# A change to a kernel

A Trainium2 kernel in raw Bass. Each change is traced through the code before it is run; then its result is given, and at the end why.

## The inputs

From the reference program:

~~~python
D_MODEL = 2048
BATCH = 1
SEQ = 256
DEPTH = 1
N_Q_HEADS = 16
N_KV_HEADS = 4
Q_GROUP = N_Q_HEADS // N_KV_HEADS
HEAD_DIM = 128
WINDOW = 128
BLOCK = 128
ATTN_WIDTH = N_Q_HEADS * HEAD_DIM
KV_WIDTH = N_KV_HEADS * HEAD_DIM
SSM_WIDTH = D_MODEL // 2
SSM_GROUP = 16
SSM_GROUPS = SSM_WIDTH // SSM_GROUP
SSM_STATE = 64
DT_MIN = 1e-3
DT_MAX = 1e-1
PEER_HEADS = 8
N_KEYS = 128
N_EXPERTS = N_KEYS * N_KEYS
PEER_QDIM = 256
PEER_HALF = PEER_QDIM // 2
PEER_TOPK = 16
PEER_TOKEN_BLOCK = 128
RMS_EPS = 1e-6
IN_WIDTH = ATTN_WIDTH + 2 * KV_WIDTH + SSM_WIDTH + 2 * D_MODEL
IN_SPLITS = (ATTN_WIDTH, ATTN_WIDTH + KV_WIDTH, ATTN_WIDTH + 2 * KV_WIDTH,
             ATTN_WIDTH + 2 * KV_WIDTH + SSM_WIDTH,
             ATTN_WIDTH + 2 * KV_WIDTH + SSM_WIDTH + D_MODEL)
DEPTH_2 = 2
N_MIXERS = 2
N_LAYERS_A = (DEPTH_2 + 1) // 2
N_LAYERS_B = DEPTH_2 // 2
DSA_PATTERNS = ((128, 1), (512, 4), (2048, 16))
DSA_GROUPS = len(DSA_PATTERNS)
DSA_HEADS = 16
DSA_HEAD_DIM = 128
def setup_inputs(seed=0):
    out = dict(first_inputs(seed))
    for name, value in second_inputs(seed + 1).items():
        if name != "x":
            out[name + "_2"] = value
    return out
def setup_inputs(seed=0):
    import zlib
    import numpy as np
    out = dict(_drawn_inputs(seed))
    spreads = {}
    factors = {'mix_norm_g': 4.53,
     'q_norm_g': 8.0,
     'k_norm_g': 8.0,
     'attn_sink': 5.259,
     'ssm_a_re': 8.0,
     'ssm_b_re': 3.217,
     'ssm_b_im': 3.179,
     'ssm_c_re': 3.21,
     'ssm_c_im': 3.207,
     'ffn_norm_g': 3.057,
     'mla_q_norm_2': 8.0,
     'mla_kv_norm_2': 8.0,
     'ln_g_2': 3.99,
     'ln_b_2': 3.876}
    for name, (base, spread) in spreads.items():
        noise = np.random.default_rng([zlib.crc32(name.encode()), seed]).standard_normal(out[name].shape)
        drawn = base * np.exp(spread * noise) if base else spread * noise
        out[name] = __import__('jax').numpy.asarray(drawn.astype(out[name].dtype))
    for name, factor in factors.items():
        out[name] = (out[name] * factor).astype(out[name].dtype)
    return out
~~~

## The kernel

This version passes the check below. Parts that the changes do not touch are left out, as marked.

~~~python
from contextlib import ExitStack
import numpy as np
import concourse.bass as bass
from concourse import mybir
F32 = mybir.dt.float32
F32R = mybir.dt.float32r
I32 = mybir.dt.int32
U32 = mybir.dt.uint32
ALU = mybir.AluOpType
ACT = mybir.ActivationFunctionType
AX_X = mybir.AxisListType.X
ds = bass.ds
P = 128
SEQ = 256
NT = SEQ // P
D = 2048
KT = D // P
NC = 512
PK = 2
PARTS = KT // PK
RING = 4
HEADS = 16
HD = 128
QUAD = NC // HD
# ... lines 25 to 28 left out
SSM_C = 16
# ... lines 30 to 33 left out
CHUNKS = SEQ // CHUNK
POWERS = CHUNK + 1
PADDED = POWERS + 1
SSM_COLS = CHUNK * 2 * SSM_C
# ... lines 38 to 40 left out
NKEYS = 128
# ... lines 42 to 44 left out
QR = 512
# ... lines 46 to 66 left out
ROWS = 4
NVEC = 42
# ... lines 69 to 73 left out
        at, n = CONST[name]
# ... lines 75 to 90 left out
def after(n, lead=0):
    return n + 1 + lead
W_U, W_G, W_K, W_V, W_Q, W_GLU, W_O, W_OUT, W_PQ = 0, 2, 10, 11, 12, 16, 20, 24, 28
W_DSA = 32
# ... lines 95 to 102 stand in the diff
X_IN, X_U, X_B = 0, (8, 10), tuple(12 + B_TURNS * k for k in range(SSM_KT))
X_K = 16 + B_TURNS * (SSM_KT - 1)
X_Q, X_MER, X_H2, X_PQ = X_K + 2, X_K + 10, X_K + 18, X_K + 26
X_DSA_IN = X_PQ + 3 * 4
# ... lines 107 to 110 left out
FULL = (NC,) * PARTS
L_YS, L_AO, L_DO, L_MO = 0, 4, 12, 20
R_IN, R_MER, R_H2, R_DSA, R_MLA, R_CQ = 0, 8, 16, 24, 32, 40
H_A, H_D, H_M = 0, HEADS, 2 * HEADS
S_A, S_D, S_M = 0, HEADS, HEADS + NG * HEADS
A_GLU, A_O, A_OUT = PARTS * (W_GLU - W_V), PARTS * (W_O - W_V), PARTS * (W_OUT - W_V)
A_END = A_OUT + PARTS * 4
# ... lines 118 to 141 left out
def a_place(u):
    return (u + PARTS // 2) % PARTS
# ... lines 144 to 162 left out
PAIR_SLABS = 5
# ... lines 164 to 173 left out
    cols = []
# ... lines 175 to 178 left out
        for kind, which in PAIR_ORDER:
# ... lines 180 to 193 left out
UQ_W = 2 * (HD + ROPE_B)
# ... lines 195 to 222 left out
        at = M_PART["z", i, PARTS - 1] + 2
# ... lines 224 to 246 left out
    at = 0
# ... lines 248 to 264 left out
        self.tensor, self.at, self.end = tensor, start, end
    def take(self, *shape):
        n = int(np.prod(shape))
        v = self.tensor[:, self.at:self.at + n]
        self.at += n
        assert self.at <= self.end, (self.at, self.end)
        if len(shape) > 1:
            names = " ".join("abcde"[:len(shape)])
            v = v.rearrange(f"p ({names}) -> p {names}", **dict(zip("abcde", shape)))
        return v
def program(nc, I, out, table, stream, wide, narrow, latent, early, matrices):
    ctx = ExitStack()
    with ctx:
        WIDTH = 53208 - 2 * RING * PK * NC - 2 * KT * SEQ
        ROUNDED = WIDTH - 2 * (2 * QR // P) * SEQ - 2 * HEADS * SEQ
        with nc.sbuf_tensor("arena_below", [P, ROUNDED], F32):
            with nc.sbuf_tensor("arena_rounded", [P, WIDTH - ROUNDED], F32R) as same:
                pass
        arena = ctx.enter_context(nc.sbuf_tensor("arena", [P, WIDTH], F32))
        w_hi = ctx.enter_context(nc.sbuf_tensor("weights_high", [P, RING, PK, NC], F32R))
        w_lo = ctx.enter_context(nc.sbuf_tensor("weights_low", [P, RING, PK, NC], F32R))
        XH = ctx.enter_context(nc.sbuf_tensor("input_high", [P, KT, SEQ], F32R))
        XL = ctx.enter_context(nc.sbuf_tensor("input_low", [P, KT, SEQ], F32R))
        PS = ctx.enter_context(nc.psum_tensor("products", [P, 8, NC], F32))
        TURN_BANK, SCORE_BANK, P_BANK, O_BANK = 4, 4, 6, 7
        KEY_BANKS = (6, 0, 0, 0)
        def sem(name):
            return ctx.enter_context(nc.semaphore(name))
        cols = Columns(arena, 0, WIDTH)
        const = cols.take(N_CONST)
        ring = cols.take(RING, PK, NC)
        X = cols.take(NT, D)
        early_in = cols.take(NVEC + PAIRS)
        vec = early_in[:, 0:NVEC]
        small = Columns(arena, cols.at, cols.at + 170)
        eps_rms, eps_ln, half_pi = small.take(1), small.take(1), small.take(1)
        full_sq, full_root, full_inv = small.take(NT), small.take(NT), small.take(NT)
# ... lines 302 to 304 left out
        ln_stats = sinks.rearrange("p a h -> p (a h)").rearrange("p (t n s) -> p t n s", t=NT, n=4)
        ln_moments = head_sq[:, 0:2 * NT].rearrange("p (t a) -> p t a", a=2)
# ... lines 307 to 317 left out
        cols = Columns(arena, phase, WIDTH)
# ... lines 319 to 332 left out
        QT = cols.take(2, QUAD, SEQ)
        PA = cols.take(2, NT, SEQ)
# ... lines 335 to 337 left out
        cols = Columns(arena, shared, WIDTH)
        BP = cols.take(UNITS, 2, CHUNK, 2, SSM_C)
        BT = cols.take(2, UNITS, P)
# ... lines 341 to 354 left out
        in_x = Columns(X.rearrange("p t d -> p (t d)"), 0, NT * D)
        bc = in_x.take(2, 2, 2, UNITS, SSM_C)
        taps_of = [bc[:, k].rearrange("p m r u c -> p (m r u c)").rearrange("p (q n) -> p q n", q=4) for k in range(2)]
        turn_t = in_x.take(4, UNITS, CHUNKS)
# ... lines 359 to 367 stand in the diff
        KK = cols.take(QUAD, NKEYS)
        key_scores = cols.take(NT, QUAD, NKEYS)
        key_left = cols.take(NT, QUAD, NKEYS)
        pairs = key_left.rearrange("p t h k -> p (t h k)").rearrange("p (m k) -> p m k", m=NT * 2)
        pairs_left = key_scores.rearrange("p t h k -> p (t h k)").rearrange("p (m k) -> p m k", m=NT * 2)
        top_v = cols.take(NT * QUAD, TOPK)
        top_i = cols.take(NT * QUAD, TOPK).bitcast(U32)
        top_f = cols.take(NT * QUAD, TOPK)
# ... lines 376 to 385 left out
        gates = cols.take(PEER_H // 2 * NT * 2, TOPK)
        acts = cols.take(2, TOPK)
# ... lines 388 to 393 stand in the diff
        causal = masks[:, NG * NT * SEQ:(NG + 1) * NT * SEQ].rearrange("p (t k) -> p t k", t=NT)
        norm = masks[:, (NG + 1) * NT * SEQ:]
# ... lines 396 to 404 left out
        QKD = cols.take(2, NG, 2, SEQ)
        VD = cols.take(2, NG, NT, HD)
        ZD = cols.take(2, SEQ)
        PD = cols.take(NT, NG * SEQ)
# ... lines 409 to 413 left out
        cols = Columns(arena, second, WIDTH)
        kpe_rows = cols.take(NT, 2, ROPE_B)
        KPE = cols.take(2, SEQ)
        QM, QPM, KM = cols.take(2, 2, SEQ), cols.take(2, SEQ), cols.take(2, 2, SEQ)
        qpe_rows = cols.take(2, NT, 2, ROPE_B)
        VM = cols.take(2, NT, 2, HD)
        PM = cols.take(2, NT, SEQ)
# ... lines 421 to 423 left out
        cols = Columns(arena, ROUNDED, WIDTH)
        CH, CL = cols.take(2 * QR // P, SEQ), cols.take(2 * QR // P, SEQ)
        ZM = cols.take(HEADS, SEQ)
        cols = Columns(same, 0, WIDTH - ROUNDED)
        CHR, CLR = cols.take(2 * QR // P, SEQ), cols.take(2 * QR // P, SEQ)
# ... lines 429 to 434 left out
        part_in = [sem(f"part_in{s}") for s in range(RING)]
        hi_made = sem("hi_made")
        lo_made = sem("lo_made")
        parts_used = sem("parts_used")
        turned_hi = sem("turned_hi")
        lhs_hi, lhs_lo = sem("lhs_hi"), sem("lhs_lo")
        evac = [sem("evac_even"), sem("evac_odd")]
        turn_ready = sem("turn_ready")
        turned = sem("turned")
# ... lines 444 to 446 left out
        roots = sem("roots")
        row_scales = sem("row_scales")
# ... lines 449 to 463 left out
        out_done = sem("out_done")
        gain_in, keys_in = sem("gain_in"), sem("keys_in")
# ... lines 466 to 471 stand in the diff
        weights_ready, diag_ready, sums_read = sem("weights_ready"), sem("diag_ready"), sem("sums_read")
        dots_ready, dots_gelu, x2_ready = sem("dots_ready"), sem("dots_gelu"), sem("x2_ready")
# ... lines 474 to 481 left out
        def fill(sp, w, lead, sources, parts=range(PARTS)):
            for u in parts:
                if PARTS * w + u >= RING:
                    sp.wait_ge(lo_made, PARTS * w + u - RING + 1 + PARTS * lead)
                sp.dma_start(ring[:, u % RING, :, 0:sources[u].shape[-1]], sources[u]).then_inc(part_in[u % RING], 16)
        def parts_of(weights, col, width=NC):
            v = weights.rearrange("(s k p) n -> s p k n", k=PK, p=P)
            return [v[s, :, :, ds(col, width)] for s in range(v.shape[0])]
        def bank(b):
            return 2 * (b % 2)
        def split_hi(act, w, lead, parts, widths=FULL):
            for u in parts:
                act.wait_ge(part_in[u % RING], 16 * (PARTS // RING * w + u // RING + 1) + 16 * (PARTS // RING) * lead)
                if PARTS * w + u >= RING:
                    act.wait_ge(parts_used, PARTS * w + u - RING + 1 + PARTS * lead)
                at = slice(0, widths[u])
                nc.scalar.activation(w_hi[:, u % RING, :, at], ring[:, u % RING, :, at], ACT.Copy).then_inc(hi_made, 1)
# ... lines 499 to 501 left out
        def split_lo(eng, ops, w, lead, parts, widths=FULL):
            for u in parts:
                eng.wait_ge(hi_made, PARTS * w + u + 1 + PARTS * lead)
                at = slice(0, widths[u])
                ops.tensor_tensor(w_lo[:, u % RING, :, at], ring[:, u % RING, :, at],
                                  w_hi[:, u % RING, :, at].bitcast(F32), op=ALU.subtract).then_inc(lo_made, 1)
        def lhs_split_hi(act, src, pairs, to=0):
            for u in pairs:
                nc.scalar.activation(XH[:, 2 * (to + u):2 * (to + u) + 2], src[:, 2 * u:2 * u + 2], ACT.Copy)\
                    .then_inc(lhs_hi, 1)
        def lhs_split_lo(dve, first, src, n_pairs, to=0):
            for u in range(n_pairs) if isinstance(n_pairs, int) else n_pairs:
                dve.wait_ge(lhs_hi, first + u + 1)
                at = slice(2 * (to + u), 2 * (to + u) + 2)
# ... lines 516 to 522 stand in the diff
                    continue
                if j == 0 and b >= 2:
                    pe.wait_ge(evac[b % 2], 2 * (b // 2) + b_lead)
                if need is not None:
                    pe.wait_ge(lhs_lo, need + j + 1)
                if turned_at is not None:
                    pe.wait_ge(turned, after(turned_at + j))
# ... lines 530 to 536 stand in the diff
                            mm = nc.tensor.matmul(PS[:, bank(b) + t, 0:width], x[:, x0 + n, at], y, start=n == 0 and m == 0,
                                                  stop=n == len(parts) * PK - 1 and m == 2)
                if NT - 1 in tiles:
                    mm.then_inc(parts_used, 1)
            return mm
        def made(eng, w, lead=0, part=PARTS - 1):
            eng.wait_ge(parts_used, PARTS * w + part + 1 + PARTS * lead)
        def moved(eng, b, lead=0):
            eng.wait_ge(evac[b % 2], 2 * (b // 2) + 2 + lead)
        def turn(pe, x, lead, blocks, need=None):
            if x >= 2:
                pe.wait_ge(turned, (x - 1 if need is None else need) + lead)
                if blocks[0].shape[1] != P:
                    pe.sem_inc(apart["pe"], 1)
            at = 0
            for b in blocks:
                k, n = b.shape
                nt = nc.tensor.transpose(PS[0:n, TURN_BANK + x % 2, at:at + k], b, ident[0:k, 0:k])
                at += k
            nt.then_inc(turn_ready, 1)
        def take_turn(act, x, lead, dst, gain=None):
            act.wait_ge(turn_ready, after(x, lead))
            b = TURN_BANK + x % 2
            for k in range(2):
# ... lines 561 to 571 stand in the diff
            if u % 2 == 0:
                pe.wait_ge(x_quarter_in[u // 2], 16)
            if u >= 4:
                pe.wait_ge(turned, after(X_IN + u - 4))
            for k in range(2):
                for t in range(NT):
                    at = (NT * k + t) * P
                    nt = nc.tensor.transpose(PS[:, start_bank(u), at:at + P], X[:, t, (2 * u + k) * P:(2 * u + k + 1) * P], ident)
            nt.then_inc(turn_ready, 1)
        def start_turn_hi(act, u):
            act.wait_ge(turn_ready, after(X_IN + u))
            for k in range(2):
                mv = nc.scalar.activation(XH[:, 2 * u + k], PS[:, start_bank(u), k * SEQ:(k + 1) * SEQ], ACT.Copy,
                                          scale=vec[:, 2 * u + k:2 * u + k + 1])
            mv.then_inc(turned_hi, 1)
        def start_turn_lo(dve, u):
            dve.wait_ge(turned_hi, R_IN + u + 1)
            for k in range(2):
                mv = nc.vector.scalar_tensor_tensor(out=XL[:, 2 * u + k], in0=PS[:, start_bank(u), k * SEQ:(k + 1) * SEQ],
# ... lines 591 to 608 left out
        def leave(act, dst, b, func):
            for t in range(NT):
                mv = nc.scalar.activation(dst[:, t], PS[:, bank(b) + t], func, scale=full_inv[:, t:t + 1])
            mv.then_inc(evac[b % 2], 2)
        def head_roots_of(act, b, w, w_lead, scr):
            made(act, w, w_lead)
            for t in range(NT):
                for h in range(QUAD):
                    nc.scalar.activation(scr[:, t, h * HD:(h + 1) * HD], PS[:, bank(b) + t, h * HD:(h + 1) * HD],
                                         ACT.Square, scale=full_inv[:, t:t + 1],
                                         accum_out=head_sq[:, t * QUAD + h:t * QUAD + h + 1])
            act.drain()
            nc.scalar.activation(head_root, head_sq, ACT.Sqrt, scale=1.0 / HD, bias=eps_rms).then_inc(head_roots, 1)
        def scale_heads(dve, b, n_use, lead, dst):
# ... lines 623 to 628 left out
            nc.vector.tensor_tensor(
# ... lines 630 to 632 left out
                op=ALU.mult).then_inc(evac[b % 2], 2)
        def o_bank(kind, h):
            return PS[:, O_BANK, (h % 2) * SEQ:(h % 2 + 1) * SEQ]
        A_TURN_BANK, A_SCORE_BANK = 4, 5
        def a_part(pe, a):
            slab, u = W_V + a // PARTS, a % PARTS
            if a < A_GLU:
                product(pe, slab - W_V + B_V, 0, slab, 0, range(PARTS), part_range=[u])
            elif a < A_O:
                b = B_GLU + 2 * (slab - W_GLU)
                if u < PARTS // 2:
                    product(pe, b, 0, slab, 0, range(0, PARTS // 2), L_YS, part_range=[u])
                else:
                    product(pe, b + 1, 0, slab, 0, range(PARTS // 2, PARTS), part_range=[u - PARTS // 2])
            else:
# ... lines 648 to 657 stand in the diff
                    pe.wait_ge(p_ready, after(H_A + h))
                    pe.wait_ge(pt_ready, 1 + h)
                    if h == 0:
# ... lines 661 to 665 left out
                if k == A_LAST:
                    i, col = h // QUAD, (h % 2) * SEQ
# ... lines 668 to 672 left out
                    for kk in range(NT):
                        mm = nc.tensor.matmul(PS[:, O_BANK, col:col + SEQ], v_rows[:, kk, i * HD:(i + 1) * HD],
                                              PTA[:, h % 2, kk * SEQ:(kk + 1) * SEQ], start=kk == 0, stop=kk == NT - 1)
                    mm.then_inc(pv_made, 1)
            for h, k in a_heads(a):
                if k == 0:
# ... lines 679 to 683 left out
                    for t in range(NT):
                        mm = nc.tensor.matmul(PS[:, A_SCORE_BANK, t * SEQ:(t + 1) * SEQ], QT[:, i % 2, c, t * P:(t + 1) * P],
                                              KTA[:, i], start=True, stop=True)
                    mm.then_inc(score_made, 1)
            j = a_turn(a)
            if j is not None:
# ... lines 690 to 692 left out
                pe.wait_ge(turned, after(X_K + j - 1))
# ... lines 694 to 697 left out
                nt.then_inc(turn_ready, 1)
            u = a_late_turn(a, A_OUT)
            if u is not None:
                pe.wait_ge(merged, 1 + u // 2 + 1)
                pe.wait_ge(score_read, 1 + HEADS)
# ... lines 703 to 712 stand in the diff
                    act.wait_ge(p_turned, 1 + after(h))
                    act.wait_ge(pv_made, 1 + max(h - 1, 0))
                    nc.scalar.activation(PTA[:, h % 2], PS[:, P_BANK], ACT.Copy).then_inc(pt_ready, 1)
                if k == A_LAST:
                    act.wait_ge(pv_made, 1 + after(h))
                    nc.scalar.activation(YT[:, h], o_bank("A", h), ACT.Copy).then_inc(o_read, 1)
            j = a_turn(a)
            if j is not None:
# ... lines 721 to 723 left out
                act.wait_ge(turn_ready, after(X_K + j))
                if i >= 2:
                    act.wait_ge(score_made, QUAD * (i - 1))
                nc.scalar.activation(dst[:, 2 * u:2 * u + 2], PS[:, A_TURN_BANK].rearrange("p (k t) -> p k t", k=2), ACT.Copy,
                                     scale=gain).then_inc(turned, 1)
            for h, k in a_heads(a):
                if k == 1:
                    act.wait_ge(bias_ready, after(H_A + h))
                    for t in range(NT):
                        nc.scalar.activation(sink_exp[:, h % 2, t:t + 1], sinks[:, 1, h:h + 1], ACT.Exp,
                                             bias=exp_bias[:, h % 2, t:t + 1])
                    for t in range(NT):
                        e = nc.scalar.activation(PA[:, h % 2, t], PA[:, h % 2, t], ACT.Exp, scale=SCALE_A,
                                                 bias=exp_bias[:, h % 2, t:t + 1], accum_out=exp_sum[:, h % 2, t:t + 1])
# ... lines 738 to 762 left out
            if 0 <= i < 4 and m == PARTS // 2:
                made(act, W_GLU + i, 0, PARTS // 2 - 1)
                wait_from(act, gated, i)
                nc.scalar.activation(gate_rows[:, 0], PS[:, bank(0):bank(0) + 2], ACT.Sigmoid).then_inc(evac[0], 2)
            u = a_late_turn(a, A_OUT)
            if u is not None:
                x, to = X_MER + u, 2 * a_place(u)
                made(act, W_O + 3, 0, u)
                act.wait_ge(turn_ready, after(x))
                for k in range(2):
                    mv = nc.scalar.activation(XH[:, to + k], PS[:, TURN_BANK + x % 2, k * SEQ:(k + 1) * SEQ], ACT.Copy)
# ... lines 774 to 790 stand in the diff
            i, m = divmod(a - 2 * PARTS, PARTS)
            for h, k in a_heads(a):
                if k == 1:
# ... lines 794 to 796 left out
                    nc.vector.reciprocal(exp_inv[:, h % 2], exp_sum[:, h % 2])
# ... lines 798 to 801 left out
            if 0 <= i < QUADS and m == 0:
                if i == 0:
                    ys_here(dve)
                if i >= 2:
                    dve.wait_ge(turn_ready, after(X_Q + 2 * (i - 2) + 1))
                scale_heads(dve, B_Q + i, 1, i, rows[:, i % 2])
            for h, k in a_heads(a):
                if k == 0:
                    dve.wait_ge(score_made, after(S_A + h))
                    dve.wait_ge(p_turned, 1 + max(h - 1, 0))
                    for t in range(NT):
                        mv = nc.vector.scalar_tensor_tensor(out=PA[:, h % 2, t], in0=dist[:, t], scalar=sinks[:, 0, h:h + 1],
# ... lines 814 to 842 left out
            if 1 <= i <= 4 and m == 0:
# ... lines 844 to 846 left out
                nc.vector.tensor_tensor(gate_rows[:, 0], PS[:, bank(b):bank(b) + 2], GA[:, :, at], op=ALU.mult)\
                    .then_inc(evac[b % 2], 2)
# ... lines 849 to 851 left out
            if u is not None:
                x, to = X_MER + u, 2 * a_place(u)
                dve.wait_ge(turned_hi, R_MER + u + 1)
                for k in range(2):
                    mv = nc.vector.tensor_tensor(XL[:, to + k], PS[:, TURN_BANK + x % 2, k * SEQ:(k + 1) * SEQ],
                                                 XH[:, to + k].bitcast(F32), op=ALU.subtract)
                mv.then_inc(turned, 1)
            i, m = divmod(a - A_OUT, PARTS)
            if 1 <= i <= 4 and m == 0:
                b, at = B_OUT + i - 1, slice((i - 1) * NC, i * NC)
                if i == 1:
# ... lines 863 to 877 stand in the diff
            p, m = divmod(n, PAIR_PARTS)
            if p < DSA_PAIRS and 20 <= m:
# ... lines 880 to 883 left out
        D_TURN_BANK, D_SCORE_BANK = 4, 5
        D_BLOCKS = ((0, 0), (0, 1), (1, 1))
        def head_pe(pe, hh, k):
            p, head, buf = hh // 2, H_D + hh, hh % 2
            slab = B_DSA + PAIR_SLABS * p
            xs = X_DSA + PAIR_TURNS * p + (4 if buf else 0)
            if k < NG:
                s = S_D + NG * hh + k
                pe.wait_ge(turned, after(X_DSA + PAIR_TURNS * p + ((0, 1, 2), (4, 5, 6))[buf][k]))
                pe.wait_ge(score_read, 1 + s)
                at = 0
                for t in range(NT):
                    seen = (t + 1) * P
                    mm = nc.tensor.matmul(PS[:, D_SCORE_BANK, at:at + seen], QKD[:, buf, k, 0, t * P:(t + 1) * P],
# ... lines 898 to 923 left out
        def head_dve(dve, hh, k):
            p, head, buf = hh // 2, H_D + hh, hh % 2
            par2 = head % 2
            if 1 <= k <= NG:
# ... lines 928 to 933 left out
                for t in range(NT):
                    seen = (t + 1) * P
                    mv = nc.vector.tensor_tensor(PD[:, t, g * seen:(g + 1) * seen], PS[:, D_SCORE_BANK, at:at + seen],
# ... lines 937 to 958 left out
                nc.vector.tensor_tensor(YD[:, hh], o_bank("D", hh), ZD[:, buf], op=ALU.mult).then_inc(o_read, 1)
# ... lines 960 to 1083 left out
        M_TURN_BANK, M_SCORE_BANK = 4, 5
# ... lines 1085 to 1090 left out
        def mla_emptied(eng, kind, i, so_far=2):
# ... lines 1092 to 1400 left out
        def rope(dve, src, dst, cos, sin, half, signal=None, amount=0, w=None):
# ... lines 1402 to 1456 left out
        def slab_moments(dve, n, tiles=range(NT)):
            dve.drain()
            for t in tiles:
                nc.vector.bn_stats(out=ln_stats[:, t, n], in_=X[:, t, n * NC:(n + 1) * NC])
# ... lines 1461 to 1468 left out
        def sqrt_table(act):
            nc.scalar.activation(spare, eps_ln, ACT.Sqrt)
# ... lines 1471 to 1621 left out
        SUM_BANKS = (2, 3, 6, 7)
# ... lines 1623 to 1660 left out
        def add_row(dve, h, n):
# ... lines 1662 to 1664 left out
            nc.vector.scalar_tensor_tensor(out=X[:, 1], in0=row_place("up", h, n), scalar=weights[:, h % 2, n:n + 1],
                                           in1=X[:, 1], op0=ALU.mult, op1=ALU.add).then_inc(up_added, 1)
            dve.drain()
        def add_sums(dve, j):
            dve.wait_ge(up_used, up_count(2 * j + 1, TOPK - 1) + 1)
            for q in range(4):
                at = slice(q * NC, (q + 1) * NC)
                a = nc.vector.tensor_tensor(X[:, j % 2, at], PS[:, SUM_BANKS[q]], X[:, j % 2, at], op=ALU.add)
                if j == ROW_HEADS // 2 - 1:
                    a.then_inc(x2_ready, 1)
            if j < ROW_HEADS // 2 - 1:
                a.then_inc(sums_read, 1)
        def sum_row(pe, h, n):
# ... lines 1678 to 1684 stand in the diff
            row_here(pe, "up", h, n)
            row = row_place("up", h, n)
            pe.wait_ge(diag_ready, d + 1)
            last = h % 2 and (n == TOPK - 1 or by_dve(h, n + 1) and n == TOPK - 2)
            for q in range(4):
                mm = nc.tensor.matmul(PS[:, SUM_BANKS[q]], diag[:, d % ROWS], row[:, q * NC:(q + 1) * NC],
                                      start=h % 2 == 0 and n == 0, stop=bool(last))
            mm.then_inc(up_used, 1)
# ... lines 1693 to 1695 left out
        def spread_weight(act, h, n):
# ... lines 1697 to 1699 left out
            if d >= ROWS:
                act.wait_ge(up_used, d - ROWS + 1)
            nc.scalar.activation(diag[:, d % ROWS], ident, ACT.Copy, scale=weights[:, h % 2, n:n + 1]).then_inc(diag_ready, 1)
# ... lines 1703 to 1780 left out
        def rows_dve(dve, h, n):
# ... lines 1782 to 1784 left out
            if r is not None:
                if r == 2 and i == 0:
                    dve.wait_ge(lo_made, PARTS * (W_PQ + r))
                if i < RING:
                    split_lo(dve, nc.vector, W_PQ + r, 0, [i])
                if i in (6, 8, 10, 12):
                    split_lo(dve, nc.vector, W_PQ + r, 0, [RING + (i - 6) // 2])
                if r == 3 and i in (20, 22, 24, 26):
                    split_lo(dve, nc.vector, W_DSA, 0, [(i - 20) // 2])
# ... lines 1794 to 1798 left out
            if h == ROW_HEADS - 1 and n == 2:
                dve.wait_ge(pos_in, 16)
# ... lines 1801 to 1808 stand in the diff
        def turn_queries(pe, r, u):
            if u == 0:
                moved(pe, B_PQ[r])
            turn(pe, X_PQ + 3 * r + 1 + u, 0, [q_rows[:, t, k * P:(k + 1) * P] for k in (2 * u, 2 * u + 1) for t in range(NT)])
        def score_keys(pe, r):
            pe.wait_ge(turned, after(X_PQ + 3 * r + 2))
            if r == 1:
                pe.wait_ge(key_scores_in, 2)
            for t in range(NT):
                for h in range(QUAD):
                    mm = nc.tensor.matmul(PS[:, KEY_BANKS[r] + t, h * NKEYS:(h + 1) * NKEYS],
                                          QK[:, h, t * P:(t + 1) * P], KK[:, h], start=True, stop=True)
                mm.then_inc(key_scores_made, 1)
        def load_keys(act, r):
            for s, name in enumerate(("peer_sub_keys_1", "peer_sub_keys_2")):
                act.dma_start(key_rows.rearrange("p (h s) d -> p s h d", s=2)[:, s],
                              I[name][0].rearrange("h k d -> k h d")[:, 2 * r:2 * r + 2]).then_inc(keys_in, 16)
        def take_keys(act, r):
            x = X_PQ + 3 * r
            if r:
                act.wait_ge(key_scores_made, 2 * r)
            act.wait_ge(turn_ready, after(x))
            nc.scalar.activation(KK.rearrange("p h k -> p (h k)"), PS[:, TURN_BANK + x % 2], ACT.Copy).then_inc(turned, 1)
        def take_query_rows(act, r):
            made(act, W_PQ + r)
            b = B_PQ[r]
# ... lines 1835 to 1841 stand in the diff
                act.wait_ge(key_scores_made, 2 * r + t + 1)
                nc.scalar.activation(key_scores[:, t].rearrange("p h k -> p (h k)"), PS[:, KEY_BANKS[r] + t], ACT.Copy)\
                    .then_inc(key_scores_in, 1)
        def take_gates(act, chosen):
            _, m0, m1 = CHOSEN[chosen]
            act.wait_ge(gate_args, chosen + 1)
            nc.scalar.activation(gate_e[:, m0:m1], gate_e[:, m0:m1], ACT.Exp).then_inc(gate_exps, 1)
        TURNS_HI, TURNS_LO, TURNS, DECAY = range(PARS)
        SSM_TURN_BANK, BU_BANK, TAP_BANK, Y_BANK = 4, 5, 6, 7
# ... lines 1851 to 1858 left out
        def wait_from(eng, s, n):
            if n > 0:
                eng.wait_ge(s, n)
# ... lines 1862 to 2313 left out
        def _(sp):
# ... lines 2315 to 2358 left out
            for q in range(4):
                at = slice(q * NC, (q + 1) * NC)
                sp.wait_ge(ln_done, PARTS + q + 1)
                sp.dma_start(out[0].rearrange("(t p) d -> p t d", p=P)[:, :, at], X[:, :, at]).then_inc(out_done, 16)
            sp.wait_ge(out_done, 64)
        @block.gpsimd
        def _(pool):
            for started in from_one:
                pool.sem_inc(started, 1)
            def rounds(w, n):
                with pool.Fori(0, n) as i:
                    split_lo(pool, nc.gpsimd, w, i, range(PARTS))
# ... lines 2371 to 2374 left out
            for n in range(-PARTS, SSM_SLOTS):
                if n == -1:
                    pool.wait_ge(par_ready, 3)
                    nc.gpsimd.memset(padded, 0.0).then_inc(zeroed, 1)
# ... lines 2379 to 2386 stand in the diff
                load_row(pool, kind, h, n)
            pool.wait_ge(lo_made, PARTS * (W_DSA + 1))
            rounds(W_DSA + 1, QUADS * DSA_ROUNDS + 3)
# ... lines 2390 to 2392 left out
        def _(act):
# ... lines 2394 to 2411 left out
            for n in range(-PARTS, SSM_SLOTS):
                w, u = ssm_part(n + RING)
                split_hi(act, w, 0, [u])
                ssm_act(act, n)
            finish_y(act, SSM_KT - 1)
            for a in range(A_OUT + PARTS // 2):
                hi_part(act, PARTS * W_V + a + RING)
                a_act(act, a)
            act.dma_start(gain_all, I["ffn_norm_g"].to_broadcast([P, D])).then_inc(gain_in, 16)
# ... lines 2421 to 2444 stand in the diff
                    if not by_dve(h, n):
                        spread_weight(act, h, n)
# ... lines 2447 to 2487 left out
        def _(dve):
# ... lines 2489 to 2499 left out
            for u in range(RING):
                split_lo(dve, nc.vector, W_U + 1, 0, [u])
                if u == 1:
                    dve.wait_ge(roots, 1)
                    nc.vector.reciprocal(full_inv, full_root).then_inc(row_scales, 1)
# ... lines 2505 to 2510 left out
            for n in range(-PARTS, SSM_SLOTS):
                ssm_dve(dve, n)
                split_lo(dve, nc.vector, *ssm_part_of(n + RING))
# ... lines 2514 to 2534 stand in the diff
                if h and h % 2 == 0:
                    add_sums(dve, h // 2 - 1)
                weigh_head(dve, h)
                for n in range(TOPK):
                    if h + 1 < ROW_HEADS:
                        dot_row(dve, h + 1, n)
                    elif by_dve(h, n):
# ... lines 2542 to 2570 left out
        def _(pe):
# ... lines 2572 to 2574 left out
            for u in range(PARTS):
                product(pe, B_U, 0, W_U, 0, range(PARTS), part_range=[u], turned_at=X_IN)
                if u < 2:
                    for k in range(2):
                        start_turn_pe(pe, RING + 2 * u + k)
            for n in range(-PARTS, SSM_SLOTS):
# ... lines 2581 to 2597 stand in the diff
            for h in range(ROW_HEADS):
                for n in range(TOPK):
                    if not by_dve(h, n):
# ... lines 2601 to 2610 left out
            for n in range(RING, DSA_PARTS):
                slab, u = divmod(n, PARTS)
                if slab == 0:
                    pe.wait_ge(turned, after(X_DSA_IN + 4 + u // 2))
# ... lines 2615 to 2667 left out
~~~

## The check

Each version is built for the chip and then run in the instruction-level simulator with its race detector on. The run must end, and the outputs must be finite and agree with the reference within bounds. A version can fail by a data race, a semaphore race, a deadlock, NaN or inf, wrong values, a read of memory that it has not written, or a refusal by the build. The simulator fills memory that was never written with NaN and refuses most reads of bytes that still belong to an earlier tile.

## Change 1, to the kernel above

~~~diff
--- before.py
+++ after.py
@@ -95,8 +95,8 @@
 DSA_ROUNDS = 3 * NG + 1
 W_DO = W_DSA + QUADS * DSA_ROUNDS
 W_CQ = W_DO + 4
-B_U, B_G, B_K, B_V, B_Q, B_GLU, B_O, B_OUT, B_DSA = 0, 2, 10, 11, 12, 16, 24, 28, 38
-B_PQ = (32, 33, 34, 36)
+B_U, B_G, B_K, B_V, B_Q, B_GLU, B_O, B_OUT, B_DSA = 0, 2, 10, 11, 12, 16, 24, 28, 40
+B_PQ = (32, 34, 36, 38)
 B_DO = B_DSA + QUADS * DSA_ROUNDS
 B_CQ = B_DO + 4
 B_TURNS = 4
@@ -359,9 +359,8 @@
         cos_t, sin_t = in_x.take(2, 4 * CHUNKS), in_x.take(2, 4 * CHUNKS)
         cols = Columns(arena, phase, WIDTH)
         h2 = cols.take(NT, D)
-        up_rows, down_rows = cols.take(ROWS, D), cols.take(ROWS, D)
+        down_rows = cols.take(ROWS, D)
         gain_all = down_rows[:, ROWS - 1]
-        row_scratch = up_rows[:, 0]
         q_rows = cols.take(NT, NC)
         key_rows = q_rows.rearrange("p t (h k) -> p (t h) k", k=NKEYS)[:, 0:QUAD]
         QK = cols.take(QUAD, SEQ)
@@ -388,6 +387,9 @@
         acts_g = cols.take(2, TOPK)
         weights = cols.take(2, TOPK)
         diag = cols.take(ROWS, P)
+        assert cols.at <= WIDTH - ROWS * D
+        up_rows = arena[:, WIDTH - ROWS * D:WIDTH].rearrange("p (n d) -> p n d", n=ROWS)
+        held = same[:, WIDTH - ROUNDED - ROWS * D:WIDTH - ROUNDED].rearrange("p (a s k n) -> p a s k n", a=2, s=RING, k=PK)
         cols = Columns(arena, phase, WIDTH)
         masks = cols.take(N_TABLE - N_CONST)
         mask = masks[:, 0:NG * NT * SEQ].rearrange("p (g t k) -> p g t k", g=NG, t=NT)
@@ -466,6 +468,7 @@
         key_scores_made, key_scores_in, tops_read = sem("key_scores_made"), sem("key_scores_in"), sem("tops_read")
         gate_args, gate_exps = sem("gate_args"), sem("gate_exps")
         h2_ready = sem("h2_ready")
+        row_squares, queries_made = sem("row_squares"), sem("queries_made")
         experts_ready = sem("experts_ready")
         up_in, down_in = [sem(f"up_in{g}") for g in range(ROWS)], [sem(f"down_in{g}") for g in range(ROWS)]
         up_used, up_added, down_used = sem("up_used"), sem("up_added"), sem("down_used")
@@ -516,7 +519,7 @@
                 nc.vector.tensor_tensor(XL[:, at], src[:, 2 * u:2 * u + 2], XH[:, at].bitcast(F32),
                                         op=ALU.subtract).then_inc(lhs_lo, 1)
         def product(pe, b, b_lead, w, w_lead, parts, need=None, width=NC, part_range=None, x0=0, turned_at=None,
-                    tiles=range(NT)):
+                    tiles=range(NT), beyond_ring=False):
             parts = list(parts)
             for j, u in enumerate(parts):
                 if part_range and j not in part_range:
@@ -530,7 +533,10 @@
                 pe.wait_ge(lo_made, PARTS * w + u + 1 + PARTS * w_lead)
                 for k in range(PK):
                     n = j * PK + k
-                    hi, lo = w_hi[:, u % RING, k, 0:width], w_lo[:, u % RING, k, 0:width]
+                    if beyond_ring and u >= RING:
+                        hi, lo = (held[:, a, u - RING, k, 0:width] for a in range(2))
+                    else:
+                        hi, lo = w_hi[:, u % RING, k, 0:width], w_lo[:, u % RING, k, 0:width]
                     for t in tiles:
                         at = slice(t * P, (t + 1) * P)
                         for m, (x, y) in enumerate(((XH, hi), (XL, hi), (XH, lo))):
@@ -561,11 +567,6 @@
                 kw = {} if gain is None else {"scale": gain(k)}
                 mv = nc.scalar.activation(dst[:, k], PS[:, b, k * SEQ:(k + 1) * SEQ], ACT.Copy, **kw)
             mv.then_inc(turned, 1)
-        def row_roots(act, src, scr, n):
-            for t in range(NT):
-                nc.scalar.activation(scr, src[:, t], ACT.Square, accum_out=full_sq[:, t:t + 1])
-                act.drain()
-            nc.scalar.activation(full_root, full_sq, ACT.Sqrt, scale=1.0 / n, bias=eps_rms).then_inc(roots, 1)
         def start_bank(u):
             return TURN_BANK + u % 4
         def start_turn_pe(pe, u):
@@ -648,10 +649,8 @@
                 x0 = 2 * (a_place(u) - u)
                 if a < A_OUT:
                     product(pe, B_O + slab - W_O, 0, slab, 0, range(PARTS), L_AO, part_range=[u], x0=x0)
-                elif a < A_END:
+                else:
                     product(pe, B_OUT + slab - W_OUT, 0, slab, 0, range(PARTS), part_range=[u], x0=x0, turned_at=X_MER)
-                else:
-                    query_part(pe, slab - W_PQ, u)
         def a_pe(pe, a):
             for h, k in a_heads(a):
                 if k == A_TURN:
@@ -703,10 +702,7 @@
                 turn(pe, X_MER + u, 0, [GB[:, t, k * P:(k + 1) * P] for k in (2 * u, 2 * u + 1) for t in range(NT)])
             u = a_late_turn(a, A_END)
             if u is not None:
-                moved(pe, B_OUT + u // 2)
-                turn(pe, X_H2 + u, 0, [X[:, t, k * P:(k + 1) * P] for k in (2 * u, 2 * u + 1) for t in range(NT)])
-            if a == A_END + 3:
-                turn_keys(pe, 0)
+                x_turn_pe(pe, u)
         def a_act(act, a):
             for h, k in a_heads(a):
                 if k == A_TURN:
@@ -774,17 +770,7 @@
                 mv.then_inc(turned_hi, 1)
             u = a_late_turn(a, A_END)
             if u is not None:
-                x, to = X_H2 + u, 2 * a_place(u)
-                made(act, W_OUT + 3, 0, u)
-                act.wait_ge(turn_ready, after(x))
-                for k in range(2):
-                    mv = nc.scalar.activation(XH[:, to + k], PS[:, TURN_BANK + x % 2, k * SEQ:(k + 1) * SEQ], ACT.Copy,
-                                              scale=vec[:, 16 + 2 * u + k:17 + 2 * u + k])
-                mv.then_inc(turned_hi, 1)
-            if a == A_END + 3:
-                row_roots(act, X, row_scratch, D)
-                act.wait_ge(turned, after(X_H2 + 7))
-                take_keys(act, 0)
+                x_turn_hi(act, u)
         def a_dve(dve, a):
             if a == 0:
                 scale_heads(dve, B_K, 0, 0, ks_rows)
@@ -863,15 +849,139 @@
                     dve.wait_ge(x_in, 16)
                 made(dve, W_OUT + i - 1)
                 nc.vector.tensor_tensor(X[:, :, at], PS[:, bank(b):bank(b) + 2], X[:, :, at], op=ALU.add).then_inc(evac[b % 2], 2)
+                slab_moments(dve, i - 1)
             u = a_late_turn(a, A_END)
             if u is not None:
-                x, to = X_H2 + u, 2 * a_place(u)
-                dve.wait_ge(turned_hi, R_H2 + u + 1)
-                for k in range(2):
-                    mv = nc.vector.scalar_tensor_tensor(out=XL[:, to + k], in0=PS[:, TURN_BANK + x % 2, k * SEQ:(k + 1) * SEQ],
-                                                        scalar=vec[:, 16 + 2 * u + k:17 + 2 * u + k],
-                                                        in1=XH[:, to + k].bitcast(F32), op0=ALU.mult, op1=ALU.subtract)
-                mv.then_inc(turned, 1)
+                x_turn_lo(dve, u)
+        def x_turn_pe(pe, u):
+            moved(pe, B_OUT + u // 2)
+            turn(pe, X_H2 + u, 0, [X[:, t, k * P:(k + 1) * P] for k in (2 * u, 2 * u + 1) for t in range(NT)])
+        def x_turn_hi(act, u):
+            x, to = X_H2 + u, 2 * a_place(u)
+            made(act, W_OUT + 3, 0, u)
+            act.wait_ge(turn_ready, after(x))
+            for k in range(2):
+                mv = nc.scalar.activation(XH[:, to + k], PS[:, TURN_BANK + x % 2, k * SEQ:(k + 1) * SEQ], ACT.Copy,
+                                          scale=vec[:, 16 + 2 * u + k:17 + 2 * u + k])
+            mv.then_inc(turned_hi, 1)
+        def x_turn_lo(dve, u):
+            x, to = X_H2 + u, 2 * a_place(u)
+            dve.wait_ge(turned_hi, R_H2 + u + 1)
+            for k in range(2):
+                mv = nc.vector.scalar_tensor_tensor(out=XL[:, to + k], in0=PS[:, TURN_BANK + x % 2, k * SEQ:(k + 1) * SEQ],
+                                                    scalar=vec[:, 16 + 2 * u + k:17 + 2 * u + k],
+                                                    in1=XH[:, to + k].bitcast(F32), op0=ALU.mult, op1=ALU.subtract)
+            mv.then_inc(turned, 1)
+        def hold_hi(act, u):
+            act.wait_ge(part_in[u % RING], 16 * (PARTS // RING * W_PQ + u // RING + 1))
+            nc.scalar.activation(held[:, 0, u - RING], ring[:, u % RING], ACT.Copy).then_inc(hi_made, 1)
+        def hold_lo(eng, ops, u):
+            eng.wait_ge(hi_made, PARTS * W_PQ + u + 1)
+            ops.tensor_tensor(held[:, 1, u - RING], ring[:, u % RING], held[:, 0, u - RING].bitcast(F32), op=ALU.subtract)\
+                .then_inc(lo_made, 1)
+        def first_queries_pe(pe):
+            for u in range(PARTS):
+                mm = query_part(pe, 0, u, [0])
+                if u in (1, 2):
+                    x_turn_pe(pe, u + 5)
+                if u == 3:
+                    turn_keys(pe, 0)
+            mm.then_inc(queries_made, 1)
+            for u in range(PARTS):
+                query_part(pe, 0, u, [1])
+                if u == 0:
+                    turn_tile_queries(pe, 0)
+                if u == 1:
+                    score_tile_keys(pe, 0)
+            turn_tile_queries(pe, 1)
+            query_part(pe, 1, 0)
+            score_tile_keys(pe, 1)
+            turn_keys(pe, 1)
+            for u in range(1, PARTS):
+                query_part(pe, 1, u)
+        def turn_tile_queries(pe, t):
+            pe.wait_ge(evac[0], B_PQ[0] + t + 1)
+            turn(pe, X_PQ + 1 + t, 0, [q_rows[:, t, k * P:(k + 1) * P] for k in range(QUAD)])
+        def score_tile_keys(pe, t):
+            pe.wait_ge(turned, after(X_PQ + 1 + t))
+            for h in range(QUAD):
+                mm = nc.tensor.matmul(PS[:, KEY_BANKS[0] + t, h * NKEYS:(h + 1) * NKEYS],
+                                      QK[:, h, t * P:(t + 1) * P], KK[:, h], start=True, stop=True)
+            mm.then_inc(key_scores_made, 1)
+        def next_hi(act, u):
+            act.wait_ge(part_in[u], 16 * (PARTS // RING * (W_PQ + 1) + 1))
+            made(act, W_PQ, 0, u)
+            nc.scalar.activation(w_hi[:, u], ring[:, u], ACT.Copy).then_inc(hi_made, 1)
+        def take_tile_rows(act, t):
+            if t == 0:
+                act.wait_ge(row_scales, 2)
+                act.wait_ge(queries_made, 1)
+            else:
+                made(act, W_PQ)
+            nc.scalar.activation(q_rows[:, t], PS[:, bank(B_PQ[0]) + t], ACT.Copy, scale=full_inv[:, t:t + 1]).then_inc(evac[0], 1)
+        def take_tile_queries(act, t):
+            x = X_PQ + 1 + t
+            act.wait_ge(turn_ready, after(x))
+            nc.scalar.activation(QK[:, :, t * P:(t + 1) * P], PS[:, TURN_BANK + x % 2].rearrange("p (k t) -> p k t", k=QUAD),
+                                 ACT.Copy).then_inc(turned, 1)
+        def take_tile_scores(act, t):
+            act.wait_ge(key_scores_made, t + 1)
+            nc.scalar.activation(key_scores[:, t].rearrange("p h k -> p (h k)"), PS[:, KEY_BANKS[0] + t], ACT.Copy)\
+                .then_inc(key_scores_in, 1)
+        def first_queries_act(act):
+            hold_hi(act, 5)
+            x_turn_hi(act, 6)
+            act.wait_ge(row_squares, 1)
+            nc.scalar.activation(full_root, full_sq, ACT.Sqrt, bias=eps_rms).then_inc(roots, 1)
+            x_turn_hi(act, 7)
+            hold_hi(act, 6)
+            act.wait_ge(turned, after(X_H2 + 7))
+            take_keys(act, 0)
+            hold_hi(act, 7)
+            take_tile_rows(act, 0)
+            take_tile_queries(act, 0)
+            next_hi(act, 0)
+            take_tile_scores(act, 0)
+            load_keys(act, 1)
+            for u in range(1, RING):
+                next_hi(act, u)
+            take_tile_rows(act, 1)
+            take_tile_queries(act, 1)
+            take_tile_scores(act, 1)
+            take_gates(act, 0)
+            take_keys(act, 1)
+            split_hi(act, W_PQ + 1, 0, range(RING, RING + 2))
+            take_gates(act, 1)
+            split_hi(act, W_PQ + 1, 0, range(RING + 2, PARTS))
+            take_query_rows(act, 1)
+            act.sem_inc(evac[1], 8)
+            for u in range(2):
+                take_turn(act, X_PQ + 4 + u, 0, QK[:, 2 * u:2 * u + 2])
+            load_keys(act, 2)
+            split_hi(act, W_PQ + 2, 0, range(RING))
+        def first_queries_dve(dve):
+            a_dve(dve, A_END)
+            dve.drain()
+            for t in range(NT):
+                nc.vector.bn_aggr(out=ln_moments[:, t], in_=ln_stats[:, t].rearrange("p n s -> p (n s)"))
+            dve.drain()
+            nc.vector.tensor_tensor(full_sq, ln_moments[:, :, 0], ln_moments[:, :, 0], op=ALU.mult)
+            dve.drain()
+            nc.vector.tensor_tensor(full_sq, full_sq, ln_moments[:, :, 1], op=ALU.add).then_inc(row_squares, 1)
+            x_turn_lo(dve, 6)
+            dve.wait_ge(lo_made, PARTS * W_PQ + RING + 1)
+            hold_lo(dve, nc.vector, 5)
+            x_turn_lo(dve, 7)
+            hold_lo(dve, nc.vector, 6)
+            dve.wait_ge(roots, 2)
+            nc.vector.reciprocal(full_inv, full_root).then_inc(row_scales, 1)
+            hold_lo(dve, nc.vector, 7)
+            dve.drain()
+            dve.wait_ge(gain_in, 16)
+            for t in range(NT):
+                m = nc.vector.scalar_tensor_tensor(out=h2[:, t], in0=X[:, t], scalar=full_inv[:, t:t + 1], in1=gain_all,
+                                                   op0=ALU.mult, op1=ALU.mult)
+            m.then_inc(h2_ready, 1)
         def hi_part(act, n):
             split_hi(act, n // PARTS, 0, [n % PARTS])
         def head_steps(n):
@@ -1678,7 +1788,6 @@
             d = up_count(h, n)
             if h % 2 == 0 and n == 0:
                 if h == 0:
-                    moved(pe, B_PQ[1])
                     pe.wait_ge(key_scores_in, 2)
                 else:
                     pe.wait_ge(sums_read, h // 2)
@@ -1801,8 +1910,9 @@
                 rope_angles(dve)
             if h == ROW_HEADS - 1 and n == 8:
                 rope_tables(dve)
-        def query_part(pe, r, u):
-            product(pe, B_PQ[r], 0, W_PQ + r, 0, range(PARTS), part_range=[u], x0=2 * (a_place(u) - u), turned_at=None if r else X_H2)
+        def query_part(pe, r, u, tiles=range(NT)):
+            return product(pe, B_PQ[r], 0, W_PQ + r, 0, range(PARTS), part_range=[u], x0=2 * (a_place(u) - u),
+                           turned_at=None if r else X_H2, tiles=tiles, beyond_ring=r == 0)
         def turn_keys(pe, r):
             pe.wait_ge(keys_in, 32 * (r + 1))
             turn(pe, X_PQ + 3 * r, 0, [key_rows[:, h] for h in range(QUAD)])
@@ -1835,7 +1945,7 @@
             act.wait_ge(h2_ready, 1)
             for t in range(NT):
                 q = nc.scalar.activation(q_rows[:, t], PS[:, bank(b) + t], ACT.Copy, scale=full_inv[:, t:t + 1])
-            q.then_inc(evac[b % 2], 6 if r == 1 else 2)
+            q.then_inc(evac[b % 2], 2)
         def take_key_scores(act, r):
             act.wait_ge(tops_read, r)
             for t in range(NT):
@@ -2379,8 +2489,13 @@
                 ssm_pool(pool, n)
             pool.wait_ge(lo_made, PARTS * W_V + RING)
             split_lo(pool, nc.gpsimd, W_V, 0, range(RING, PARTS))
-            rounds(W_Q, 4 * 4 + 2)
+            rounds(W_Q, 4 * 4)
+            split_lo(pool, nc.gpsimd, W_PQ, 0, range(RING))
+            hold_lo(pool, nc.gpsimd, RING)
+            pool.wait_ge(lo_made, PARTS * (W_PQ + 1))
+            split_lo(pool, nc.gpsimd, W_PQ + 1, 0, range(RING))
             pool.wait_ge(h2_ready, 1)
+            pool.wait_ge(parts_used, PARTS * (W_PQ + 1))
             for kind, h, n in ROW_ORDER:
                 if kind == "down" and n == 0 and (h < 3 or h % 4 == 0):
                     pool.wait_ge(experts_ready, h // 4 + 3 if h >= 4 else h + 1)
@@ -2421,24 +2536,13 @@
             load_keys(act, 0)
             act.dma_start(pos_keep, I["positions_2"].rearrange("a (t p) -> p (a t)", p=P),
                           allow_slow_non_contiguous=True).then_inc(pos_in, 16)
-            for a in range(A_OUT + PARTS // 2, A_END + PARTS):
+            for a in range(A_OUT + PARTS // 2, A_END):
                 hi_part(act, PARTS * W_V + a + RING)
                 a_act(act, a)
-            for r in range(2):
-                if r:
-                    take_keys(act, r)
-                    split_hi(act, W_PQ + r + 1, 0, range(2, RING))
-                take_query_rows(act, r)
-                for u in range(2):
-                    take_turn(act, X_PQ + 3 * r + 1 + u, 0, QK[:, 2 * u:2 * u + 2])
-                load_keys(act, r + 1)
-                if r == 0:
-                    split_hi(act, W_PQ + 1, 0, range(RING, RING + 2))
-                    take_key_scores(act, 0)
-                    split_hi(act, W_PQ + 1, 0, range(RING + 2, PARTS))
-                    split_hi(act, W_PQ + 2, 0, range(2))
-            for chosen in range(2):
-                take_gates(act, chosen)
+                if a == A_END - PARTS:
+                    sqrt_table(act)
+            hold_hi(act, RING)
+            first_queries_act(act)
             for h in range(ROW_HEADS):
                 gelu_head(act, h)
                 for n in range(TOPK):
@@ -2514,21 +2618,17 @@
                 if n < 0:
                     ssm_parameters(dve, 2 * PARTS + n)
             take_y(dve, SSM_KT - 1)
-            for a in range(A_END + PARTS):
+            for a in range(A_END):
                 a_dve(dve, a)
-            dve.wait_ge(roots, 2)
-            nc.vector.reciprocal(full_inv, full_root)
-            dve.drain()
-            dve.wait_ge(gain_in, 16)
-            for t in range(NT):
-                m = nc.vector.scalar_tensor_tensor(out=h2[:, t], in0=X[:, t], scalar=full_inv[:, t:t + 1], in1=gain_all,
-                                                   op0=ALU.mult, op1=ALU.mult)
-            m.then_inc(h2_ready, 1)
+            first_queries_dve(dve)
             for chosen in range(2):
                 for step in range(CHOICES - 1):
                     choose(dve, chosen, step)
             for n in range(TOPK):
                 dot_row(dve, 0, n)
+                if n % 2 and n // 2 < RING:
+                    dve.wait_ge(hi_made, PARTS * (W_PQ + 2))
+                    split_lo(dve, nc.vector, W_PQ + 1, 0, [RING + n // 2])
             for chosen in range(2):
                 choose(dve, chosen, CHOICES - 1)
             for h in range(ROW_HEADS):
@@ -2581,17 +2681,10 @@
                 w, u = ssm_part(n)
                 product(pe, w - W_U + B_U, 0, w, 0, range(PARTS), part_range=[u])
                 ssm_pe(pe, n)
-            for a in range(A_END + PARTS):
+            for a in range(A_END):
                 a_part(pe, a)
                 a_pe(pe, a)
-            query_part(pe, 1, 0)
-            for u in range(2):
-                turn_queries(pe, 0, u)
-            query_part(pe, 1, 1)
-            score_keys(pe, 0)
-            turn_keys(pe, 1)
-            for u in range(2, PARTS):
-                query_part(pe, 1, u)
+            first_queries_pe(pe)
             for u in range(2):
                 turn_queries(pe, 1, u)
             score_keys(pe, 1)
~~~

### Trace

1. Hunks in order.
- B_PQ becomes (32, 34, 36, 38) and B_DSA becomes 40.
- `up_rows` moves to the last 8192 columns; `held` is an F32R view of them; `down_rows`, `q_rows` and later buffers shift down by 8192.
- New semaphores are `row_squares` and `queries_made`.
- `product` gains `beyond_ring`; `row_roots` and `row_scratch` go.
- A-phase steps from A_END on move into `first_queries_pe/act/dve`, and row moments come from bn_stats in `ln_stats`.
- `moved(pe, B_PQ[1])` goes; the evac increment of 6 becomes 2, plus `act.sem_inc(evac[1], 8)`.
- Pool runs 16 rounds, four splits, one hold and four splits; DVE takes W_PQ+1 parts 4 to 7 between dots.

2. Space. `held` has 2·4·2·512 = 8192 columns, equal to ROWS·D. WIDTH is 53208−8192−8192 = 36824, and WIDTH−ROUNDED is 4096+8192 = 12288, so `held` fits inside `same`. The old `cols` fitted in WIDTH, and the new one is exactly 8192 shorter, so `assert cols.at <= WIDTH - ROWS * D` holds.

3. Are the moved bytes free? `gain_all` and `key_rows` are loaded on Act after a = A_OUT+3. Act has by then waited for the late turns of GB, if those end at A_OUT+2. The new code places turns 6 and 7 after parts 1 and 2, which agrees with that. The exact A-phase layout is left out. GA, YT and the head buffers are consumed upstream of those turns. `hold_hi(act, RING)` comes later still, after A_END−1, behind waits on W_OUT products, so `held` lands on dead data.

4. Evac counts. After b = 30 and b = 31 both semaphores are at 32. For b = 32, PE waits `evac[0]` >= 32. The two `take_tile_rows` add 1 each, giving 33 and 34, and `turn_tile_queries` waits B_PQ[0]+t+1 = 33, 34. b = 34 waits 34, and its move gives 36; b = 36 waits 36 and gives 38; b = 38 gives 40. B_DSA = 40 waits 40. For b = 41 the wait is 40, and `evac[1]` is 32+8 = 40. The last earlier wait printed on it is 32, for turns 6 and 7, and Act adds 8 after taking those. No wait is met by the wrong increment.

5. `hi_made`. W_V = 11, so A_END = 8·17 = 136. The last `hi_part` index is 88+135+4 = 227, W_PQ part 3, giving count 228. Holds 4 to 7 give 229 to 232, `next_hi` 0 to 3 gives 233 to 236, and the splits of 4 to 7 reach 240. `hold_hi` waits part_in 16·(56+2), the same turn as `split_hi` would.

6. `lo_made`. Pool's 16 rounds from W_Q = 12 end at slab 27, count 224; the splits give 228; the hold gives 229. DVE waits 229 and holds 5 to 7, giving 232. Pool waits 232 and reaches 236. DVE waits `hi_made` 240, which implies `parts_used` 236 and therefore `lo_made` 236. It then reaches 240 at n = 1, 3, 5, 7. The increments of the two engines never interleave.

7. Are weights overwritten while the second pass needs them? Pass t = 0 does not increment `parts_used`, since `NT - 1 in tiles` is false; pass t = 1 does. `next_hi` waits `made(act, W_PQ, 0, u)`, so w_hi[u] has been read by both passes. Pool writes w_lo[u] after that hi. For parts 4 to 7 of W_PQ+1, `hi_made` 240 covers all four w_lo slots. Held parts are read until `parts_used` 232, and Pool waits that before any row DMA into `up_rows`.

8. Ring slots. Filling W_PQ+1 part 0 needs `lo_made` 229, the hold of part 4, which itself waited for its hi. Part 3 needs 232. Neither copy's source is lost.

9. Moments. `slab_moments` drains before reading X. Each dependent step up to `full_sq` has a drain, and mean² + var is the mean square, so the Sqrt without scale is right. `ln_stats` lies over `sinks`, 2·4·6 = 48 values. The printed readers of `sinks` are A heads, finished before A_OUT+8. Later readers, if any, are left out. `head_sq` is likewise past its use. `row_scales` goes 1 to 2 and the wait is 2; `roots` likewise.

10. Turns. `after(X_H2+7)` = X_PQ. The sequence is keys X_PQ, tiles +1 and +2, keys(1) +3, queries +4 and +5. Each turn waits `turned` >= x−1, so its bank's previous tenant x−2 has been taken. DVE's increment for turn 7 precedes Act's for keys because Act waits for it.

11. Aliases. `key_rows` is q_rows[:, 0]. Rows of tile 0 are written after `take_keys(0)` saw the transpose. `load_keys(act, 1)` follows `take_tile_scores(0)`, which follows the turn of tile 0. `take_query_rows(1)` follows `take_keys(1)`. QK is rewritten after `key_scores_made` 2, and KK waits the same count.

12. Banks. Pass 0 fills bank 0 and pass 1 bank 1; Act reads bank 0 only after `queries_made`, whose matmul is the last into bank 0. Scores use 6 and 7, one tile each. PE writes bank 0 for b = 34 after `evac[0]` 34. With B_PQ[1] in bank 0, SUM_BANKS 2 and 3 no longer hold queries, so removing `moved` is sound. `score_keys(1)` in banks 0 and 1 follows `evac[0]` 36 in `turn_queries`.

13. Cycles? Act waits `row_squares`, which DVE gives before `x_turn_lo(6)`. DVE waits `roots`, given before `x_turn_hi(7)`. PE part 4 needs Pool's hold, which has no dependence on PE's second pass. Act's `take_gates(0)` needs both tiles' scores at most, already taken, provided `gate_args` comes before step CHOICES−1; `choose` is left out. Then the hi splits of 4 to 7 need `parts_used` 233 to 236, which PE reaches without `take_keys(1)`. DVE at n = 1 waits 240, reached after `take_gates(1)`. `take_query_rows(1)` then waits for DVE's dots up to n = 7, whose rows Pool loads after 232. Nothing closes a loop.

14. Operands. Pool's `hold_lo` reads and writes SBUF only, like `split_lo`. `held` uses the F32R name and is read by matmul under it. `mm` is returned by `product`, and with tiles=[0] it carries no other increment.

15. Left out: any further callers of the deleted `row_roots` and `row_scratch`, where the rope scratch lives, and the load of the second layer's table. Old offsets could have been relied on there; no printed line shows such a reliance.

16. The riskiest new access is the row DMA into `up_rows` over `held`, closed by `pool.wait_ge(parts_used, PARTS * (W_PQ + 1))`. The counts, banks and aliases all agree, so a pass is forecast. The remaining doubt is in the unseen second-layer placement.

Verdict before the run: it passes the check (chance of passing: 75 in 100).

### Result

The version passed the check. It also gave the right result on a Trainium2 chip.

## Why change 1 passed

A near version failed with a semaphore race:

~~~text
SemaphoreRace: DVE (I-10004) increments semaphore 105:lo_made from 236 to 237 and is not ordered after SP (I-26603)'s wait for it >= 234, which can be met by Pool (I-1836) (incremented it to 234) and also by this update: on hardware the wait may pass after either.
~~~

From that version to this one:

~~~diff
--- before.py
+++ after.py
@@ -2628,4 +2628,5 @@
                 dot_row(dve, 0, n)
                 if n % 2 and n // 2 < RING:
+                    dve.wait_ge(hi_made, PARTS * (W_PQ + 2))
                     split_lo(dve, nc.vector, W_PQ + 1, 0, [RING + n // 2])
             for chosen in range(2):
~~~

The delicate place is `lo_made` on slab W_PQ+1. Pool raises it 232 to 236 with `split_lo(pool, nc.gpsimd, W_PQ + 1, 0, range(RING))`, and DVE raises it 236 to 240.

SP's `fill` waits `PARTS * w + u - RING + 1`. For W_PQ+1 = 29 and part 5 that is 232+5-4+1 = 234, meaning that the low half of part 1 is done and ring slot 1 may be refilled.

Without `dve.wait_ge(hi_made, PARTS * (W_PQ + 2))`, `split_lo` on part 4 waits only for `hi_made` 237. That high half needs part 4's fill (wait 233) and `parts_used` 233. Neither orders DVE after SP's later wait for 234, or after Pool's increment to 234 that this wait counts, so DVE's 236 to 237 increment is unordered with it. This is the message's pair.

The added line asks for 240, the high half of part 7. Act makes it after part 7 has landed, and SP issued that fill after its waits 233 to 236. Act's `parts_used` wait of 236 likewise puts PE past its `lo_made` waits 233 to 236. Every wait that Pool must meet has then passed before DVE increments.

The deciding rule, that a wait met by one engine's increment must not also be open to an unordered increment from another engine in its place, comes from the message.

The trace in hindsight. The forecast was right. Step 6 decided it: it named the 240 wait and drew `parts_used` 236 and `lo_made` 236 from it, so the two engines' increments do not mix. Step 8 took SP's `fill` waits of 229 and 232, for the copies' sources only; the trace did not follow those of 233 to 236, among them the 234 that the message names. These close through part 7's arrival. Steps 3, 9, 13 and 15 leaned on left-out lines (A-phase layout, later readers of `sinks`, `choose`, second-layer placement). The pass shows no fault there under the checker, and the chip run gave the right result.

To carry over. When the increments of one counting semaphore pass from one engine to another, check, for every wait on the counts due from the first, the DMA queue's refill waits included, that the second engine's first increment is ordered after that wait or after the increments that it counts.
